# A change to a kernel

A Trainium2 kernel in raw Bass. Each change is traced through the code before it is run; then its result is given, and at the end why.

## The inputs

From the reference program:

~~~python
D_MODEL = 1024
BATCH = 1
SEQ = 128
DEPTH = 2
DEC_BATCH = 1
DEC_SEQ = 1024
PAST_LEN = 128
GRID_W = 64
GROUP_W = 256
D_MIX = 4 * GROUP_W
HEAD_DIM = 64
A_HEADS = 4
CHUNK = 128
C_Q_HEADS = 4
C_KV_HEADS = 2
C_GROUPS = C_Q_HEADS // C_KV_HEADS
WINDOW = 128
QBLK = 128
D_HEADS = 4
WIN_R = 8
WIN_C = 16
CONV_W = 3
ROPE_BASE = 10000.0
EPS = 1e-6
NEG = -1e30
SPLIT_SIZES = (GROUP_W, GROUP_W, GROUP_W,
               GROUP_W, GROUP_W, GROUP_W, GROUP_W,
               C_Q_HEADS * HEAD_DIM, C_KV_HEADS * HEAD_DIM, C_KV_HEADS * HEAD_DIM, GROUP_W,
               D_HEADS * HEAD_DIM, D_HEADS * HEAD_DIM, D_HEADS * HEAD_DIM, GROUP_W)
D_IN = 7 * GROUP_W + (C_Q_HEADS + 2 * C_KV_HEADS) * HEAD_DIM + GROUP_W + 3 * D_HEADS * HEAD_DIM + GROUP_W
kernel_name = 'hybrid_diffusion_denoise_step'
_drawn_inputs = setup_inputs
def setup_inputs(seed: int = 0) -> dict:
    key = jax.random.key(seed)
    ks = jax.random.split(key, 20)
    nrm = jax.random.normal
    f32 = jnp.float32
    return {
        'x_prompt': nrm(ks[0], (BATCH, SEQ, D_MODEL), f32),
        'x_sample': nrm(ks[1], (DEC_BATCH, DEC_SEQ, D_MODEL), f32),
        'cache_c_k': nrm(ks[2], (DEC_BATCH, DEPTH, PAST_LEN, C_KV_HEADS, HEAD_DIM), f32),
        'cache_c_v': nrm(ks[3], (DEC_BATCH, DEPTH, PAST_LEN, C_KV_HEADS, HEAD_DIM), f32),
        'cache_d_k': nrm(ks[4], (DEC_BATCH, DEPTH, PAST_LEN, D_HEADS, HEAD_DIM), f32),
        'cache_d_v': nrm(ks[5], (DEC_BATCH, DEPTH, PAST_LEN, D_HEADS, HEAD_DIM), f32),
        'c': nrm(ks[6], (DEC_BATCH, D_MODEL), f32),
        'c_ctx': nrm(ks[7], (D_MODEL,), f32),
        'norm_g': 1.0 + 0.02 * nrm(ks[8], (DEPTH, D_MODEL), f32),
        'w_mod': 0.5 * D_MODEL ** -0.5 * nrm(ks[9], (DEPTH, D_MODEL, 3 * D_MODEL), f32),
        'b_mod': 0.02 * nrm(ks[10], (DEPTH, 3 * D_MODEL), f32),
        'w_in': D_MODEL ** -0.5 * nrm(ks[11], (DEPTH, D_MODEL, D_IN), f32),
        'w_out': D_MIX ** -0.5 * nrm(ks[12], (DEPTH, D_MIX, D_MODEL), f32),
        'w_s': CHUNK ** -0.5 * nrm(ks[13], (DEPTH, A_HEADS, CHUNK, CHUNK), f32),
        'b_s': 1.0 + 0.02 * nrm(ks[14], (DEPTH, A_HEADS, CHUNK), f32),
        'w_conv': CONV_W ** -0.5 * nrm(ks[15], (DEPTH, CONV_W, GROUP_W), f32),
        'sink': 0.5 * nrm(ks[16], (DEPTH, C_Q_HEADS), f32),
        'rpb': 0.1 * nrm(ks[17], (DEPTH, D_HEADS, 2 * WIN_R - 1, 2 * WIN_C - 1), f32),
        'final_g': 1.0 + 0.02 * nrm(ks[18], (D_MODEL,), f32),
    }
def setup_inputs(seed=0):
    import zlib
    import numpy as np
    out = dict(_drawn_inputs(seed))
    spreads = {}
    factors = {'cache_c_k': 8.0,
     'cache_c_v': 7.693,
     'cache_d_k': 6.697,
     'cache_d_v': 5.416,
     'norm_g': 2.882,
     'b_s': 8.0,
     'sink': 64.0,
     'rpb': 64.0,
     'final_g': 2.874}
    for name, (base, spread) in spreads.items():
        noise = np.random.default_rng([zlib.crc32(name.encode()), seed]).standard_normal(out[name].shape)
        drawn = base * np.exp(spread * noise) if base else spread * noise
        out[name] = __import__('jax').numpy.asarray(drawn.astype(out[name].dtype))
    for name, factor in factors.items():
        out[name] = (out[name] * factor).astype(out[name].dtype)
    return out
~~~

## The kernel

This version passes the check below. Parts that the changes do not touch are left out, as marked.

~~~python
from contextlib import ExitStack
import numpy as np
import concourse.bass as bass
from concourse import mybir
F32 = mybir.dt.float32
F32R = mybir.dt.float32r
I32 = mybir.dt.int32
ALU = mybir.AluOpType
ACT = mybir.ActivationFunctionType
AX_X = mybir.AxisListType.X
P = 128
D_MODEL = 1024
DEPTH = 2
SEQ = 128
DEC_SEQ = 1024
T = DEC_SEQ + SEQ
KT = D_MODEL // P
CH = 384
NCH = T // CH
TT = T // P
LT = DEC_SEQ // P
GRID_W = 64
ROWS = DEC_SEQ // GRID_W
WIN_R = 8
WIN_C = 16
HEAD_DIM = 64
EPS = 1e-6
NEG = -1e30
SCALE = HEAD_DIM ** -0.5
ROPE_BASE = 10000.0
TILES = [("av", 0), ("av", 1), ("az", 0), ("au", 0), ("az", 1), ("au", 1),
# ... lines 32 to 34 left out
N_IN = len(TILES)
NO = {x: n for n, x in enumerate(TILES)}
N_TILES = N_IN + KT
COLUMNS = {"au": 0, "av": 256, "az": 512, "bb": 768, "bc": 1024, "bh": 1280, "bz": 1536, "cq": 1792,
           "ck": 2048, "cv": 2176, "cz": 2304, "dq": 2560, "dk": 2816, "dv": 3072, "dz": 3328}
C_HEADS = (0, 2, 1, 3)
COPIED = ("av", "bc", "cq", "ck", "cv", "dv", "dk", "dq")
RSQRT_MAGIC = 0x5F3759DF
QR, QC = 8, 16
KR, KC = QR + WIN_R // 2, 2 * WIN_C
BLK_R = P // KC
N_CG = GRID_W // QC
N_BLK = ROWS // BLK_R
BIAS_CLASS = (0, 1, 1, 2)
N_CLASS = 3
TABLES = 6
S_W = P + KR * KC
assert S_W == 512
def d_keys(i):
    rg, cg = divmod(i, N_CG)
    return (0, ROWS - KR)[rg], min(max(cg * QC - WIN_C // 2, 0), GRID_W - KC)
GROUPS = (("D", 0), ("C", 0), ("C", 1), ("D", 1))
UNITS = [(mixer, i, t, r) for mixer, t in GROUPS for i in range(LT + 1) for r in range(2)]
NU = len(UNITS)
GROUP_U = 2 * (LT + 1)
GROUP_P = LT + 1
def bias_table(u):
    _, i, t, r = UNITS[u]
    rg, cg = divmod(i, N_CG)
    return (((t * 2 + rg) * N_CLASS + BIAS_CLASS[cg]) * 2) + r
N_TABLES = 4 * 2 * N_CLASS
READERS = [[u for u in range(NU) if UNITS[u][0] == "D" and UNITS[u][1] < LT and bias_table(u) == m]
           for m in range(N_TABLES)]
def build(nc, xT, cond, w_mod, b_mod, norm_g, final_g, w_tiles, w_sT, b_s, w_conv, sink, rpb,
          cckT, ccv, cdkT, cdv, ident_c, rope_c, band_c, row_c, col_c, yT, sckT, scvT, sdkT, sdvT):
    with ExitStack() as ctx:
        def sb(name, shape, dt=F32):
            return ctx.enter_context(nc.sbuf_tensor(name, shape, dt))
        def sem(name):
            return ctx.enter_context(nc.semaphore(name))
        x_kept = nc.dram_tensor("x_kept", [P, KT, T], F32, kind="Internal").ap()
# ... lines 76 to 85 left out
        ident = sb("ident", [P, P])
        row_mask = sb("row_mask", [P, 2, KR])
        col_mask = sb("col_mask", [P, N_CLASS, KC])
        ck_c = sb("ck_c", [P, P])
        cv_c = sb("cv_c", [P, P])
        ck_d = sb("ck_d", [P, 2, P])
        mods = sb("mods", [P, DEPTH, 24, 2])
        mod = sb("mod", [P, 24, 2])
        layer_g = sb("layer_g", [P, DEPTH, KT])
        silu = sb("silu", [P, KT, 2])
        fin_g = sb("fin_g", [P, KT])
        conv_w = sb("conv_w", [P, 2, 3])
        sinks = sb("sinks", [P, 4])
        stat = sb("stat", [P, 4, 4])
        psum = ctx.enter_context(nc.psum_tensor("psum", [P, 8, 512], F32))
        qC, kC, qD, kD = (lambda t: slots[:, t]), slots[:, 2], (lambda t: slots[:, 3 + t]), (lambda t: slots[:, 5 + t])
# ... lines 102 to 105 left out
        V_CTX, V_CACHE = N_CG * N_BLK, N_CG * N_BLK + 1
        dv_kept = (slots[:, 3], slots[:, 10])
        flat_prob = prob[:, :, :].rearrange("p a n -> p (a n)")
# ... lines 109 to 120 left out
        BANK_A = 6
        LAT, CTX = slice(0, DEC_SEQ), slice(DEC_SEQ, T)
        def chunks(ap):
            return ap.rearrange("p (c n) -> p c n", c=NCH)
        def tile_read(eng, n):
            eng.wait_ge(set_free[n % 2], n // 2 + 1)
        def tile_psum(n):
            return psum[:, 3 * (n % 2):3 * (n % 2) + 3, 0:CH]
# ... lines 129 to 139 left out
        gate_start = sem("gate_start")
        stage = slots[:, :, :].rearrange("p a n -> p (a n)")
        MOD_W = 2 * D_MODEL
# ... lines 143 to 148 left out
        CONSTS = 7
        with nc.Block() as block:
            @block.sync
            def _(sp):
                sp.dma_start(cond_sb, cond).then_inc(consts_in, 16)
                sp.dma_start(ident[:, :], ident_c).then_inc(consts_in, 16)
                sp.dma_start(bmod_sb, b_mod).then_inc(consts_in, 16)
                sp.dma_start(layer_g[:, :, :], norm_g).then_inc(consts_in, 16)
# ... lines 157 to 169 left out
            def _(act):
                act.wait_ge(consts_in, 16 * CONSTS)
                nc.scalar.activation(tanh_c, cond_sb, ACT.Tanh, scale=0.5).then_inc(cond_tanh, 1)
                act.wait_ge(x_in, 16 * KT)
                nc.scalar.activation(squares, xy[:, 0], ACT.Square).then_inc(x_squared, 1)
                for k in range(1, KT):
                    if k > 1:
                        act.wait_ge(squares_added, k - 1)
                    nc.scalar.activation(square, xy[:, k], ACT.Square).then_inc(x_squared, 1)
# ... lines 179 to 195 left out
            def _(dve):
                step = [0]
                def own(ins):
                    ins.then_inc(pro_step, 1)
                    step[0] += 1
                def settle():
                    dve.wait_ge(pro_step, step[0])
                own(nc.vector.memset(silu_c, 0.0))
                nc.vector.memset(stat[:, :, 3], 1.0).then_inc(gate_start, 1)
                dve.wait_ge(cond_tanh, 1)
                settle()
                own(nc.vector.scalar_tensor_tensor(tanh_c, tanh_c, 1.0, cond_sb, ALU.add, ALU.mult))
                settle()
                nc.vector.tensor_scalar(silu_c[:, :, 0:2], tanh_c, 0.5, None, ALU.mult).then_inc(cond_ready, 1)
                nc.vector.tensor_scalar(silu[:, :, :], tanh_c, 0.5, None, ALU.mult).then_inc(gate_start, 1)
                for k in range(1, KT):
                    dve.wait_ge(x_squared, k + 1)
                    if k > 1:
                        dve.wait_ge(squares_added, k - 1)
                    nc.vector.tensor_tensor(squares, squares, square, ALU.add).then_inc(squares_added, 1)
                dve.wait_ge(consts_in, 16 * CONSTS)
                for cnd in range(2):
                    own(nc.vector.tensor_copy(mods[:, :, :, cnd], bmod_sb))
                settle()
                dve.wait_ge(wmod_used, KT)
                nc.vector.tensor_copy(modrow, psum[:, 0, :]).then_inc(modrow_ready, 1)
                dve.wait_ge(modT_ready, 1)
                src = psum[:, 4, :].rearrange("p (j q m) -> p q j m", j=4, q=4)
# ... lines 224 to 230 left out
        names = ["layer_in", "w_loaded0", "w_loaded1", "hi_ready", "lo_ready", "tile_done", "set_free0", "set_free1",
# ... lines 232 to 234 left out
                 "dv_natural", "swap_ready", "cos_ready", "rope_ready", "c_out", "v_out", "k_out",
                 "rope_in", "band_in", "cache0_in", "cache1_in", "bias_ready", "scores_ready", "biased",
                 "expd", "normed", "turned_a", "turned_b", "copied_a", "copied_b", "values_ready", "gated",
                 "y_hi_ready", "y_split", "y_last", "x_loaded0", "x_loaded1", "x_sq", "sq_added",
                 "act_step", "dve_step", "pool_step", "mix_in", "sink_put", "bc_used", "v1_turned",
                 "v1_natural", "chunk0_put", "chunk1_put", "zeros_put", "rstd_copied", "mod_in0", "mod_in1",
                 "mod_used", "mod_sum", "mod_read", "part_step", "bias_in0", "bias_in1", "bias_in2", "bias_in3", "bias_in4",
                 "bias_in5"]
        S = {n: sem(n) for n in names}
        nums = [S[n].num for n in names]
        layer_sems = range(min(nums), max(nums) + 1)
        assert len(layer_sems) == len(names)
        (layer_in, w_loaded0, w_loaded1, hi_ready, lo_ready, tile_done, set_free0, set_free1, ones_ready,
         sums_ready, diag_ready, rstd_ready, scaled, h_hi_ready, shifted, h_even, h_odd, mod_ready, x_saved,
         tanh_ready, av_turned, av_natural, av_normal, mixed, mix_read, ya_ready, cv_turned, cv_natural,
         dv_turned, dv_natural, swap_ready, cos_ready, rope_ready, c_out, v_out, k_out, rope_in, band_in,
         cache0_in, cache1_in, bias_ready, scores_ready, biased, expd, normed, turned_a, turned_b, copied_a,
         copied_b, values_ready, gated, y_hi_ready, y_split, y_last, x_loaded0, x_loaded1, x_sq, sq_added,
         act_step, dve_step, pool_step, mix_in, sink_put, bc_used, v1_turned, v1_natural,
         chunk0_put, chunk1_put, zeros_put, rstd_copied, mod_in0, mod_in1, mod_used,
         mod_sum, mod_read, part_step,
         bias_in0, bias_in1, bias_in2, bias_in3, bias_in4, bias_in5) = [S[n] for n in names]
        w_loaded = (w_loaded0, w_loaded1)
        set_free = (set_free0, set_free1)
        bias_in = (bias_in0, bias_in1, bias_in2, bias_in3, bias_in4, bias_in5)
        x_loaded = (x_loaded0, x_loaded1)
        diag = slots[:, 8].rearrange("p (t n) -> p t n", t=TT)
        ones = slots[:, 9, 0:P]
        RSTD_BANK = 3
        rstd_all = slots[:, 10]
        def norm_pe(pe):
            pe.wait_ge(ones_ready, 1)
            for t in range(TT):
                last = nc.tensor.matmul(psum[:, BANK_A, t:t + 1], squares[:, t * P:(t + 1) * P], ones[:, 0:1],
                                        start=True, stop=True)
            last.then_inc(sums_ready, 1)
            for t in range(TT):
                pe.wait_ge(diag_ready, t + 1)
                nc.tensor.matmul(psum[:, RSTD_BANK + t // 3, (t % 3) * P:(t % 3 + 1) * P], ones[:, :], diag[:, t],
                                 start=True, stop=True).then_inc(rstd_ready, 1)
        def rsqrt(own, settle, out, v, s0, s1):
            own(nc.vector.tensor_scalar(s0.bitcast(I32), v.bitcast(I32), 1, None, ALU.arith_shift_right))
# ... lines 277 to 288 left out
        def norm_dve(dve, own, settle):
            ms, rstd = small[:, 0, 0:TT], small[:, 1, 0:TT]
            nc.vector.memset(ones, 1.0).then_inc(ones_ready, 1)
            dve.wait_ge(sums_ready, 1)
            own(nc.vector.tensor_scalar(ms, psum[:, BANK_A, 0:TT], 1.0 / D_MODEL, EPS, ALU.mult, ALU.add))
            settle()
            rsqrt(own, settle, rstd, ms, small[:, 2, 0:TT], small[:, 3, 0:TT])
            for t in range(TT):
                nc.vector.tensor_scalar(diag[:, t], ident[:, :], rstd[:, t:t + 1], None, ALU.mult
                                        ).then_inc(diag_ready, 1)
        def pieces():
            return [(slice(0, 2), slice(0, CH), 0), (slice(2, 3), slice(0, DEC_SEQ - 2 * CH), 0),
                    (slice(2, 3), slice(DEC_SEQ - 2 * CH, CH), 1)]
        PARTS = ((LAT, 0), (CTX, 1))
        def c_keys(i):
            return [(i + d, at) for d, at in ((-1, 0), (0, P), (1, 3 * P)) if 0 <= i + d < LT]
        def base(u):
            return P if (UNITS[u][0] == "C" and UNITS[u][1] == 0) else 0
        def grid(ap):
            return ap[:, LAT].rearrange("p (r c) -> p r c", c=GRID_W)
        def queries(u):
            mixer, i, t, r = UNITS[u]
            half = slice(64 * r, 64 * r + 64)
            return (qC if mixer == "C" else qD)(t)[half, i * P:(i + 1) * P]
        def score_pieces(u):
            mixer, i, t, r = UNITS[u]
            half = slice(64 * r, 64 * r + 64)
            k = kC if mixer == "C" else kD(t)
            if i == LT:
                return [(k[half, CTX], 0, P)]
            if mixer == "C":
                off = base(u)
                return ([(k[half, j * P:(j + 1) * P], at - off, P) for j, at in c_keys(i)]
                        + [(ck_c[half, :], 2 * P - off, P)])
            row, col = d_keys(i)
            return [(ck_d[half, t, :], 0, P), (grid(k[half])[:, row:row + KR, col:col + KC], P, KR * KC)]
        def unit_width(u):
            return sum(w for _, _, w in score_pieces(u))
# ... lines 327 to 340 left out
        BLOCKS = [len(unit_values(u)) for u in range(NU)]
        def copies_a(u):
            return sum(n > 1 for n in BLOCKS[:u + 1])
        BANK_O, BANK_V = 6, 7
        LAYER_IN = 5
        def put_chunk(q, src, dst):
            col = d_keys(q)[1]
            return nc.gpsimd.tensor_copy(dst.rearrange("p (r c) -> p r c", c=KC), grid(src)[:, :, col:col + KC])
        CHUNK_W = N_BLK * P
        chunk0 = [probT[:, 0, :], probT[:, 1, :], flat_prob[:, 0:CHUNK_W], flat_prob[:, CHUNK_W:2 * CHUNK_W]]
        chunk1 = w_raw[:, 1].rearrange("p k n -> p (k n)")[:, 4 * P:4 * P + CHUNK_W]
        MOD_TILE, MOD_ROWS, THIRDS = 9, 2, 3
        mod_in = (mod_in0, mod_in1)
        mod_rows = (slots[:, 8, 0:D_MODEL], slots[:, 9, 0:D_MODEL])
        mod_part = (slots[:, 7, 0:D_MODEL], slots[:, 10, 0:D_MODEL])
        mod_sums = psum[:, BANK_V, 0:2 * KT]
        MOD_STEPS = THIRDS * KT // MOD_ROWS
        Y_SPLIT = {6: 0, 11: 1, 16: 2, 21: 3, GROUP_U + 8: 6, 2 * GROUP_U + 8: 4, 3 * GROUP_U + 8: 5}
        V1_STEPS = {GROUP_U + 6 + 2 * q: q for q in range(5)}
        W29_STEP = 3 * GROUP_U + 4
        Y_ORDER = list(Y_SPLIT.values()) + [7]
        with nc.Fori(0, DEPTH) as layer:
          with nc.Block() as block:
            @block.sync
            def _(sp):
                def load_weights(n):
                    sp.dma_start(w_raw[:, n % 2], w_tiles[layer, n]).then_inc(w_loaded[n % 2], 16)
                load_weights(0)
                load_weights(1)
                sp.dma_start(conv_w[:, :, :], w_conv[layer]).then_inc(layer_in, 16)
                sp.dma_start(sinks[:, :], sink[layer]).then_inc(layer_in, 16)
                sp.dma_start(ck_c[:, :], cckT[layer]).then_inc(layer_in, 16)
                sp.dma_start(cv_c[:, :], ccv[layer]).then_inc(layer_in, 16)
                sp.dma_start(ck_d[:, :, :], cdkT[layer]).then_inc(layer_in, 16)
                for k in range(KT):
                    sp.dma_start(x_kept[:, k], xy[:, k]).then_inc(x_saved, 16)
                sp.dma_start(wsT, w_sT[layer]).then_inc(mix_in, 16)
                sp.dma_start(bs, b_s[layer]).then_inc(mix_in, 16)
                sp.dma_start(flat_table[:, 0:2 * DEC_SEQ], rope_c).then_inc(rope_in, 16)
                def weights(lo, hi):
                    with sp.Fori(lo // 2, hi // 2) as pair:
                        for p in range(2):
                            sp.wait_ge(lo_ready, 2 * pair + p - 1)
                            sp.dma_start(w_raw[:, p], w_tiles[layer, 2 * pair + p]).then_inc(w_loaded[p], 16)
                def mod_loads(step):
                    for g in range(MOD_ROWS * step, MOD_ROWS * (step + 1)):
                        j, k = divmod(g, KT)
                        if g >= 2:
                            sp.wait_ge(mod_used, g - 1)
                        rows = (w_mod[layer, k * P:(k + 1) * P, MOD_W:] if j == 0
                                else w_mod[1, k * P:(k + 1) * P, (j - 1) * D_MODEL:j * D_MODEL])
                        sp.dma_start(mod_rows[g % 2], rows).then_inc(mod_in[g % 2], 16)
                weights(2, MOD_TILE + 1)
                sp.wait_ge(mixed, 6)
                sp.dma_start(vD[:, V_CACHE], cdv[layer, :, 0, :]).then_inc(cache0_in, 16)
                for n in range(MOD_TILE + 1, 24):
                    sp.wait_ge(lo_ready, n - 1)
# ... lines 398 to 405 left out
                def load_table(m):
                    if m >= TABLES:
                        sp.wait_ge(biased, READERS[m - TABLES][-1] + 1)
                    sp.dma_start(table[:, m % TABLES, P:S_W], rpb[layer, m]).then_inc(bias_in[m % TABLES], 16)
                sp.wait_ge(rope_ready, 3)
                for m in range(TABLES):
# ... lines 412 to 418 left out
                for _, what, m in sorted(steps):
                    if what == "table":
                        load_table(m)
                    elif what == "cache":
                        sp.wait_ge(values_ready, GROUP_P)
                        sp.dma_start(vD[:, V_CACHE], cdv[layer, :, 1, :]).then_inc(cache1_in, 16)
                    else:
                        sp.wait_ge(biased, 3 * GROUP_U)
# ... lines 427 to 444 left out
            def _(pool):
                def low_halves(lo, hi):
                    with pool.Fori(lo // 2, hi // 2) as pair:
                        for p in range(2):
                            pool.wait_ge(hi_ready, 2 * pair + p + 1)
                            nc.gpsimd.tensor_tensor(w_lo[:, p], w_raw[:, p], w_hi[:, p], ALU.subtract
                                                    ).then_inc(lo_ready, 1)
                def low_half(n):
                    pool.wait_ge(hi_ready, n + 1)
                    nc.gpsimd.tensor_tensor(w_lo[:, n % 2], w_raw[:, n % 2], w_hi[:, n % 2], ALU.subtract
                                            ).then_inc(lo_ready, 1)
# ... lines 456 to 476 left out
                def own(ins):
                    ins.then_inc(pool_step, 1)
                    step[0] += 1
                def settle():
                    pool.wait_ge(pool_step, step[0])
                pool.wait_ge(rope_ready, 3)
                nc.gpsimd.memset(table[:, :, 0:P], 0.0).then_inc(zeros_put, 1)
                def make_table(m):
                    tab = table[:, m % TABLES, P:S_W].rearrange("p (r c) -> p r c", c=KC)
                    rg, cls = m // (2 * N_CLASS) % 2, m // 2 % N_CLASS
                    rows = row_mask[:, rg, :].rearrange("p (r o) -> p r o", o=1).broadcast_to([P, KR, KC])
                    cols = col_mask[:, cls:cls + 1, :].broadcast_to([P, KR, KC])
                    pool.wait_ge(bias_in[m % TABLES], 16 * (m // TABLES + 1))
                    own(nc.gpsimd.tensor_tensor(tab, rows, tab, ALU.subtract))
                    settle()
                    nc.gpsimd.tensor_tensor(tab, tab, cols, ALU.add).then_inc(bias_ready, 1)
                def y_low(k):
                    pool.wait_ge(y_hi_ready, Y_ORDER.index(k) + 1)
                    nc.gpsimd.tensor_tensor(h_lo[:, k], xy[:, k], h_hi[:, k], ALU.subtract).then_inc(y_split, 1)
                def chunk_1(q):
                    if q >= 1:
                        pool.wait_ge(v1_turned, q)
                    put_chunk(q, dv_kept[1], chunk1).then_inc(chunk1_put, 1)
# ... lines 500 to 509 left out
            def _(act):
                def high_half(n):
                    act.wait_ge(w_loaded[n % 2], 16 * (n // 2 + 1))
                    if n >= 2:
                        act.wait_ge(tile_done, n - 1)
                    nc.scalar.copy(w_hi[:, n % 2], w_raw[:, n % 2]).then_inc(hi_ready, 1)
                high_half(0)
                nc.scalar.copy(mod[:, :, :], mods[:, layer]).then_inc(mod_ready, 1)
                high_half(1)
                for c in range(NCH):
# ... lines 520 to 535 left out
                def copy_chunk(q, bank, signal):
                    dst = vD[:, q * N_BLK:(q + 1) * N_BLK, :] if q < N_CG else vD[:, V_CTX:V_CTX + 1, :]
                    src = psum[:, bank, 0:N_BLK * P if q < N_CG else P].rearrange("p (b d) -> p b d", d=P)
                    nc.scalar.copy(dst, src).then_inc(signal, 1)
                def copy_turned(part, dst_of, count):
                    sem_in, sem_out = naturals[part]
                    for q in range(count):
                        act.wait_ge(sem_in, q + 1)
                        nc.scalar.copy(dst_of(q), psum[:, BANK_A + q % 2, 0:CH].rearrange("p (t d) -> p t d", t=3)
                                       ).then_inc(sem_out, 1)
# ... lines 546 to 548 left out
                for n, (part, t) in enumerate(TILES):
# ... lines 550 to 559 left out
                    elif part in COPIED:
# ... lines 561 to 569 left out
                        if part == "dk":
                            tile_read(act, NO["dz", 1])
                            act.wait_ge(c_out, 32)
                            act.wait_ge(cv_turned, 3)
                        if part == "dq":
                            act.wait_ge(dv_turned, N_CG + 1)
                            act.wait_ge(v_out, 32)
                        scale = -SCALE if part[1] == "q" else 1.0
                        if part == "dq":
# ... lines 579 to 587 left out
                            continue
                        nc.scalar.mul(chunks(dst), tile_psum(n), scale).then_inc(set_free[n % 2], 1)
                        if part in ("ck", "cv", "dv", "dk"):
                            tile_read(act, n)
                            out = {"ck": sckT[layer], "cv": scvT[layer], "dv": sdvT[layer, t],
                                   "dk": sdkT[layer, t]}[part]
                            done = {"dv": v_out, "dk": k_out}.get(part, c_out)
                            act.dma_start(out, dst[:, CTX]).then_inc(done, 16)
                    if (part, t) == ("au", 0):
                        copy_turned("av", two_tiles(vA), 6)
# ... lines 598 to 603 left out
                def exp_unit(u):
                    width = unit_width(u)
                    act.wait_ge(biased, u + 1)
                    if UNITS[u][0] == "C":
                        act.wait_ge(sink_put, u - GROUP_U + 1)
                        width += 1
                    row = prob[:, u % 3, 0:width]
                    nc.scalar.activation(row, row, ACT.Exp, scale=-1.0, bias=stat[:, u % 4, 0:1],
                                         accum_out=stat[:, u % 4, 1:2]).then_inc(expd, 1)
                def copy_probs(u):
                    n = BLOCKS[u] - 1
                    if n == 0:
                        return
                    act.wait_ge(turned_a, copies_a(u))
                    if u >= 2:
                        act.wait_ge(values_ready, u // 2)
                    nc.scalar.copy(probT[:, u % 2, 0:n * P], psum[:, 2 + 2 * (u % 2), 0:n * P]).then_inc(copied_a, 1)
                def y_high(k):
                    act.wait_ge(tile_done, N_IN)
                    if k < 2:
                        act.wait_ge(ya_ready, 6)
                    elif k < 4:
                        act.wait_ge(bc_used, k - 1)
                    else:
                        act.wait_ge(gated, GROUP_P * {6: 1, 4: 2, 5: 3, 7: 4}[k])
                    nc.scalar.copy(h_hi[:, k], xy[:, k]).then_inc(y_hi_ready, 1)
# ... lines 630 to 647 left out
                for f in range(KT):
# ... lines 649 to 652 left out
                    if f >= 2:
                        act.wait_ge(sq_added, f - 1)
                    nc.scalar.activation(dst, xy[:, f], ACT.Square).then_inc(x_sq, 1)
            @block.tensor
            def _(pe):
                norm_pe(pe)
                def products(p, k, order):
                    for w, h in ((w_hi, h_hi), (w_hi, h_lo), (w_lo, h_hi)):
                        for c in range(NCH):
                            last = nc.tensor.matmul(psum[:, 3 * p + c, 0:CH], w[:, p, k, :],
                                                    h[:, k, c * CH:(c + 1) * CH],
                                                    start=(k == order[0] and w is w_hi and h is h_hi),
                                                    stop=(k == order[-1] and w is w_lo))
                    return last
                def project_pair(pair, order=range(KT), until=None):
                    for p in range(2):
                        pe.wait_ge(lo_ready, 2 * pair + p + 1)
                        pe.wait_ge(set_free[p], pair)
                        for k in order:
                            if p == 0 and until:
                                until(k)
                            last = products(p, k, order)
                        last.then_inc(tile_done, 1)
                def project_first():
                    pe.wait_ge(lo_ready, 2)
                    pe.wait_ge(rstd_copied, NCH)
                    together = 5
                    for k in range(together):
                        pe.wait_ge(h_odd if k % 2 else h_even, k // 2 + 1)
                        for p in range(2):
                            products(p, k, range(KT))
                    for p in range(2):
                        for k in range(together, KT):
                            if p == 0:
                                pe.wait_ge(h_odd if k % 2 else h_even, k // 2 + 1)
                            last = products(p, k, range(KT))
                        last.then_inc(tile_done, 1)
                def project(lo, hi, order=range(KT)):
                    with pe.Fori(lo // 2, hi // 2) as pair:
                        project_pair(pair, order=order)
                def turn(src_of, count, tile, sem_out, sem_read):
                    tile_read(pe, tile - 1)
                    tile_read(pe, tile)
                    for q in range(count):
                        if q >= 2:
                            pe.wait_ge(sem_read, q - 1)
                        for i in range(3):
                            t = 3 * (q % 3) + i
                            last = nc.tensor.transpose(psum[:, BANK_A + q % 2, i * P:(i + 1) * P],
                                                       src_of(q // 3)[:, t * P:(t + 1) * P], ident[:, :])
                        last.then_inc(sem_out, 1)
                def turn_values(src, bank, signal):
                    for b in range(src.shape[-1] // P):
                        last = nc.tensor.transpose(psum[:, bank, b * P:(b + 1) * P], src[:, b * P:(b + 1) * P],
                                                   ident[:, :])
                    last.then_inc(signal, 1)
                def mod_sums_pe(j):
                    pe.wait_ge(mod_used, KT * (j + 1))
                    if j > 0:
                        pe.wait_ge(mod_read, j)
                    for f in range(KT):
                        for c in range(2):
                            last = nc.tensor.matmul(mod_sums[:, 2 * f + c:2 * f + c + 1],
                                                    mod_part[c][:, f * P:(f + 1) * P], stat[:, 0, 3:4],
                                                    start=True, stop=True, skip_group_check=True)
                    last.then_inc(mod_sum, 1)
                project_first()
                project(2, 4)
                turn(qD, 6, NO["av", 1], av_turned, av_natural)
                project(4, 8)
                pe.wait_ge(av_normal, 1)
                pe.wait_ge(mix_in, 32)
# ... lines 725 to 732 left out
                                                    vA[:, t, (2 * j + r) * 64:(2 * j + r + 1) * 64],
                                                    wsT[:, 2 * j + r, :], start=True, stop=True,
                                                    skip_group_check=True)
                    last.then_inc(mixed, 1)
                project(8, 14)
                pe.wait_ge(mix_read, 6)
                mod_sums_pe(0)
                project(14, 18)
                with pe.If(layer < DEPTH - 1):
                    mod_sums_pe(1)
                project(18, 22)
                with pe.If(layer < DEPTH - 1):
                    mod_sums_pe(2)
                    pe.wait_ge(mod_read, 3)
                turn(lambda j: kD(0), 3, NO["cv", 0], cv_turned, cv_natural)
                project(22, 26)
                pe.wait_ge(cv_natural, 3)
                tile_read(pe, NO["dv", 0])
                for q in range(N_CG + 1):
                    if q >= 2:
                        pe.wait_ge(dv_natural, q - 1)
                    if q < N_CG:
                        pe.wait_ge(chunk0_put, q + 1)
# ... lines 756 to 762 left out
                def scores(u):
                    if u >= 2:
                        pe.wait_ge(biased, u - 1)
                    for src, at, width in score_pieces(u):
                        last = nc.tensor.matmul(psum[:, u % 2, at:at + width], queries(u), src, start=True, stop=True,
                                                skip_group_check=True)
                    last.then_inc(scores_ready, 1)
# ... lines 770 to 815 left out
                def y_there(k):
                    if k == Y_ORDER[0]:
                        pe.wait_ge(y_split, KT - 1)
                    if k == Y_ORDER[-1]:
                        pe.wait_ge(y_last, 1)
# ... lines 821 to 823 left out
            def _(dve):
                told, pending = {}, {}
                def tell(ins, signal=dve_step, count=None):
                    ins.then_inc(signal, 1)
                    told[signal.name] = count or told.get(signal.name, 0) + 1
                    pending[signal.name] = (signal, told[signal.name])
                def settle():
                    for signal, count in pending.values():
                        dve.wait_ge(signal, count)
                    pending.clear()
# ... lines 834 to 836 left out
                def low(k):
                    dve.wait_ge(h_hi_ready, k + 1)
                    for cols, c in PARTS:
                        last = nc.vector.scalar_tensor_tensor(h_lo[:, k, cols], slots[:, k, cols],
                                                              mod[:, k, c:c + 1], h_hi[:, k, cols],
                                                              ALU.add, ALU.subtract)
                    last.then_inc(h_even, 1)
# ... lines 844 to 852 left out
                def y_of(part, t):
                    return xy[:, 2 * "abcd".index(part[0]) + t]
                def multiply(step):
                    for g in range(MOD_ROWS * step, MOD_ROWS * (step + 1)):
                        k = g % KT
                        dve.wait_ge(mod_in[g % 2], 16 * (g // 2 + 1))
                        for c in range(2):
                            if k == 0:
                                ins = nc.vector.tensor_scalar(mod_part[c], mod_rows[g % 2], silu[:, k, c:c + 1],
                                                              None, ALU.mult)
                            else:
                                ins = nc.vector.scalar_tensor_tensor(mod_part[c], mod_rows[g % 2],
                                                                     silu[:, k, c:c + 1], mod_part[c],
                                                                     ALU.mult, ALU.add)
                            tell(ins, part_step if c == 0 else mod_used)
                        settle()
                def read_third(j):
                    dve.wait_ge(mod_sum, j + 1)
                    dst = mod[:, 2 * KT:, :] if j == 0 else mods[:, 1, (j - 1) * KT:j * KT, :]
                    tell(nc.vector.tensor_tensor(dst, mod_sums.rearrange("p (f c) -> p f c", c=2), dst, ALU.add),
                         mod_read)
                    settle()
                    if j == 2:
                        for c in range(2):
                            tell(nc.vector.scalar_tensor_tensor(dst[:, :, c], dst[:, :, c], 1.0, layer_g[:, 1],
                                                                ALU.add, ALU.mult), part_step)
                        settle()
                n_tanh = 0
                n_rope = 0
                for n, (part, t) in enumerate(TILES):
                    y = y_of(part, t)
                    free = set_free[n % 2]
                    if (part, t) == ("az", 0):
                        dve.wait_ge(x_saved, 16 * KT)
                    if part[1] == "z":
                        dve.wait_ge(tanh_ready, n_tanh + 1)
                        th = kD(1 - n_tanh % 2) if part != "dz" else kD(1)
# ... lines 890 to 956 left out
                                tmp, psum[:, BANK_A + q % 2, 0:CH].rearrange("p (t n) -> p t n", t=3),
                                bs[:, j:j + 1, :].broadcast_to([P, 3, P]), ALU.add), mix_read)
                            settle()
                            yq = xy[:, j, c * CH:(c + 1) * CH].rearrange("p (t n) -> p t n", t=3)
                            tell(nc.vector.tensor_tensor(yq, yq, tmp, ALU.mult), ya_ready)
                    step = n - MOD_TILE
                    if 0 <= step <= MOD_STEPS:
                        j = step * MOD_ROWS // KT
                        settle()
                        if j == 1 and step * MOD_ROWS % KT == 0:
                            read_third(0)
                        if j == 0:
                            multiply(step)
                        else:
                            with dve.If(layer < DEPTH - 1):
                                if j > 1 and step * MOD_ROWS % KT == 0:
                                    read_third(j - 1)
                                if step < MOD_STEPS:
                                    multiply(step)
                settle()
                tell(nc.vector.tensor_scalar(sinks[:, :], sinks[:, :], -1.0, None, ALU.mult))
                settle()
                def bias_unit(u):
                    mixer, i, t, r = UNITS[u]
                    width = unit_width(u)
# ... lines 982 to 999 left out
                    nc.vector.tensor_tensor_reduce(out=row[:, 0:width], in0=psum[:, u % 2, 0:width], in1=bias,
                                                   scale=1.0, scalar=first, op0=ALU.add, op1=ALU.min,
                                                   accum_out=stat[:, u % 4, 0:1]).then_inc(biased, 1)
                def norm_unit(u):
                    width = unit_width(u)
                    dve.wait_ge(expd, u + 1)
                    tell(nc.vector.reciprocal(stat[:, u % 4, 2:3], stat[:, u % 4, 1:2]))
                    settle()
                    row = prob[:, u % 3, 0:width]
                    nc.vector.tensor_scalar(row, row, stat[:, u % 4, 2:3], None, ALU.mult).then_inc(normed, 1)
                def copy_probs(u):
                    b = BLOCKS[u] - 1
                    dve.wait_ge(turned_b, u + 1)
                    if u >= 2:
                        dve.wait_ge(values_ready, u // 2)
                    nc.vector.tensor_copy(probT[:, u % 2, b * P:(b + 1) * P], psum[:, 3 + 2 * (u % 2), 0:P]
                                          ).then_inc(copied_b, 1)
                def gate_pair(pair):
                    mixer, i, t, _ = UNITS[2 * pair]
                    dve.wait_ge(values_ready, pair + 1)
                    y, out = xy[:, (4 if mixer == "C" else 6) + t], psum[:, BANK_O, 0:P]
                    if mixer == "D" and i < LT:
                        rg, cg = divmod(i, N_CG)
                        y = grid(y)[:, rg * QR:(rg + 1) * QR, cg * QC:(cg + 1) * QC]
                        out = out.rearrange("p (r c) -> p r c", c=QC)
                    else:
                        y = y[:, i * P:(i + 1) * P]
                    nc.vector.scalar_tensor_tensor(y, out, 0.5, y, ALU.mult, ALU.mult).then_inc(gated, 1)
# ... lines 1028 to 1040 left out
                for f in range(KT):
# ... lines 1042 to 1051 left out
                    if f >= 2:
                        dve.wait_ge(x_sq, f)
                        if f >= 3:
                            dve.wait_ge(sq_added, f - 2)
                        nc.vector.tensor_tensor(squares, squares, square, ALU.add).then_inc(sq_added, 1)
                dve.wait_ge(x_sq, KT)
                dve.wait_ge(sq_added, KT - 2)
                nc.vector.tensor_tensor(squares, squares, square, ALU.add).then_inc(sq_added, 1)
          nc.all_engine_barrier(sems_to_clear=layer_sems)
        y_scaled = sem("y_scaled")
        y_out = sem("y_out")
        with nc.Block() as block:
            @block.sync
            def _(sp):
                for k in range(KT):
                    sp.wait_ge(y_scaled, k + 1)
                    sp.dma_start(yT[k], slots[:, k]).then_inc(y_out, 16)
                sp.wait_ge(y_out, 16 * KT)
            @block.tensor
            def _(pe):
                norm_pe(pe)
            @block.vector
            def _(dve):
                step = [0]
                def own(ins):
                    ins.then_inc(dve_step, 1)
                    step[0] += 1
                def settle():
                    dve.wait_ge(dve_step, step[0])
                norm_dve(dve, own, settle)
                dve.wait_ge(rstd_ready, TT)
# ... lines 1083 to 1088 left out
    ident = np.eye(P, dtype=f)
    half = HEAD_DIM // 4
# ... lines 1091 to 1112 left out
    return ident, rope, band, np.stack(row_masks, axis=1).astype(f), np.stack(col_masks, axis=1).astype(f)
# ... lines 1114 to 1127 left out
def kernel(x_prompt, x_sample, cache_c_k, cache_c_v, cache_d_k, cache_d_v, c, c_ctx, norm_g, w_mod, b_mod,
# ... lines 1129 to 1136 left out
    def heads_c(m, axis):
        parts = np.split(m, 4, axis=axis)
        return cat([parts[h] for h in C_HEADS], axis=axis)
    def columns(part, t):
        m = a["w_in"][:, :, COLUMNS[part]:COLUMNS[part] + (P if part in ("ck", "cv") else 2 * P)]
        if part in ("cq", "cz"):
            m = heads_c(m, 2)
        return m[:, :, t * P:(t + 1) * P]
    w_out_p = cat([a["w_out"][:, :512], heads_c(a["w_out"][:, 512:768], 1), a["w_out"][:, 768:]], axis=1)
    tiles = [columns(*x) for x in TILES] + [w_out_p[:, :, f * P:(f + 1) * P] for f in range(KT)]
    ident, rope, band, rows, cols = constants()
# ... lines 1148 to 1172 left out
    args = {k: nc.dram_tensor("in_" + k, v.shape, F32, kind="ExternalInput").ap() for k, v in data.items()}
    args |= {k: nc.dram_tensor("out_" + k, s, F32, kind="ExternalOutput").ap() for k, s in outs.items()}
# ... lines 1175 to 1181 left out
~~~

## The check

Each version is built for the chip and then run in the instruction-level simulator with its race detector on. The run must end, and the outputs must be finite and agree with the reference within bounds. A version can fail by a data race, a semaphore race, a deadlock, NaN or inf, wrong values, a read of memory that it has not written, or a refusal by the build. The simulator fills memory that was never written with NaN and refuses most reads of bytes that still belong to an earlier tile.

## Change 1, to the kernel above

~~~diff
--- before.py
+++ after.py
@@ -92,6 +92,7 @@
         mods = sb("mods", [P, DEPTH, 24, 2])
         mod = sb("mod", [P, 24, 2])
         layer_g = sb("layer_g", [P, DEPTH, KT])
+        ones_m = sb("ones_m", [P, 32])
         silu = sb("silu", [P, KT, 2])
         fin_g = sb("fin_g", [P, KT])
         conv_w = sb("conv_w", [P, 2, 3])
@@ -201,7 +202,7 @@
                 def settle():
                     dve.wait_ge(pro_step, step[0])
                 own(nc.vector.memset(silu_c, 0.0))
-                nc.vector.memset(stat[:, :, 3], 1.0).then_inc(gate_start, 1)
+                nc.vector.memset(ones_m[:, :], 1.0).then_inc(gate_start, 1)
                 dve.wait_ge(cond_tanh, 1)
                 settle()
                 own(nc.vector.scalar_tensor_tensor(tanh_c, tanh_c, 1.0, cond_sb, ALU.add, ALU.mult))
@@ -238,7 +239,7 @@
                  "y_hi_ready", "y_split", "y_last", "x_loaded0", "x_loaded1", "x_sq", "sq_added",
                  "act_step", "dve_step", "pool_step", "mix_in", "sink_put", "bc_used", "v1_turned",
                  "v1_natural", "chunk0_put", "chunk1_put", "zeros_put", "rstd_copied", "mod_in0", "mod_in1",
-                 "mod_used", "mod_sum", "mod_read", "part_step", "bias_in0", "bias_in1", "bias_in2", "bias_in3", "bias_in4",
+                 "mod_used", "mod_sum", "mod_copied", "mod_turned", "mod_read", "part_step", "bias_in0", "bias_in1", "bias_in2", "bias_in3", "bias_in4",
                  "bias_in5"]
         S = {n: sem(n) for n in names}
         nums = [S[n].num for n in names]
@@ -252,7 +253,7 @@
          copied_b, values_ready, gated, y_hi_ready, y_split, y_last, x_loaded0, x_loaded1, x_sq, sq_added,
          act_step, dve_step, pool_step, mix_in, sink_put, bc_used, v1_turned, v1_natural,
          chunk0_put, chunk1_put, zeros_put, rstd_copied, mod_in0, mod_in1, mod_used,
-         mod_sum, mod_read, part_step,
+         mod_sum, mod_copied, mod_turned, mod_read, part_step,
          bias_in0, bias_in1, bias_in2, bias_in3, bias_in4, bias_in5) = [S[n] for n in names]
         w_loaded = (w_loaded0, w_loaded1)
         set_free = (set_free0, set_free1)
@@ -353,8 +354,9 @@
         mod_in = (mod_in0, mod_in1)
         mod_rows = (slots[:, 8, 0:D_MODEL], slots[:, 9, 0:D_MODEL])
         mod_part = (slots[:, 7, 0:D_MODEL], slots[:, 10, 0:D_MODEL])
-        mod_sums = psum[:, BANK_V, 0:2 * KT]
+        mod_row = flat_prob[:, 2 * CHUNK_W:3 * CHUNK_W]
         MOD_STEPS = THIRDS * KT // MOD_ROWS
+        SUM_TILES, TURN_TILES = (13, 17, 21), (15, 19, 23)
         Y_SPLIT = {6: 0, 11: 1, 16: 2, 21: 3, GROUP_U + 8: 6, 2 * GROUP_U + 8: 4, 3 * GROUP_U + 8: 5}
         V1_STEPS = {GROUP_U + 6 + 2 * q: q for q in range(5)}
         W29_STEP = 3 * GROUP_U + 4
@@ -706,16 +708,24 @@
                         last = nc.tensor.transpose(psum[:, bank, b * P:(b + 1) * P], src[:, b * P:(b + 1) * P],
                                                    ident[:, :])
                     last.then_inc(signal, 1)
-                def mod_sums_pe(j):
+                def mod_sums(j):
                     pe.wait_ge(mod_used, KT * (j + 1))
                     if j > 0:
+                        pe.wait_ge(mod_copied, j)
+                    for q in range(4):
+                        c, half = divmod(q, 2)
+                        last = nc.tensor.matmul(psum[32 * q:32 * q + 32, BANK_V, :], ones_m[:, :],
+                                                mod_part[c][:, half * 512:(half + 1) * 512],
+                                                start=True, stop=True, skip_group_check=True)
+                    last.then_inc(mod_sum, 1)
+                def mod_turn(j):
+                    pe.wait_ge(mod_copied, j + 1)
+                    if j > 0:
                         pe.wait_ge(mod_read, j)
-                    for f in range(KT):
-                        for c in range(2):
-                            last = nc.tensor.matmul(mod_sums[:, 2 * f + c:2 * f + c + 1],
-                                                    mod_part[c][:, f * P:(f + 1) * P], stat[:, 0, 3:4],
-                                                    start=True, stop=True, skip_group_check=True)
-                    last.then_inc(mod_sum, 1)
+                    for f in range(4):
+                        last = nc.tensor.transpose(psum[:, BANK_O, f * P:(f + 1) * P], mod_row[:, f * P:(f + 1) * P],
+                                                   ident[:, :])
+                    last.then_inc(mod_turned, 1)
                 project_first()
                 project(2, 4)
                 turn(qD, 6, NO["av", 1], av_turned, av_natural)
@@ -736,17 +746,29 @@
                     last.then_inc(mixed, 1)
                 project(8, 14)
                 pe.wait_ge(mix_read, 6)
-                mod_sums_pe(0)
-                project(14, 18)
+                mod_sums(0)
+                project(14, 16)
+                mod_turn(0)
+                project(16, 18)
                 with pe.If(layer < DEPTH - 1):
-                    mod_sums_pe(1)
-                project(18, 22)
+                    mod_sums(1)
+                project(18, 20)
                 with pe.If(layer < DEPTH - 1):
-                    mod_sums_pe(2)
+                    mod_turn(1)
+                project(20, 22)
+                with pe.If(layer < DEPTH - 1):
+                    mod_sums(2)
+                    pe.wait_ge(mod_read, 2)
+                    pe.wait_ge(mod_copied, 3)
+                pe.wait_ge(mod_read, 1)
+                turn(lambda j: kD(0), 3, NO["cv", 0], cv_turned, cv_natural)
+                project(22, 24)
+                pe.wait_ge(cv_natural, 3)
+                with pe.If(layer < DEPTH - 1):
+                    mod_turn(2)
+                project(24, 26)
+                with pe.If(layer < DEPTH - 1):
                     pe.wait_ge(mod_read, 3)
-                turn(lambda j: kD(0), 3, NO["cv", 0], cv_turned, cv_natural)
-                project(22, 26)
-                pe.wait_ge(cv_natural, 3)
                 tile_read(pe, NO["dv", 0])
                 for q in range(N_CG + 1):
                     if q >= 2:
@@ -866,11 +888,17 @@
                                                                      ALU.mult, ALU.add)
                             tell(ins, part_step if c == 0 else mod_used)
                         settle()
+                def copy_third(j):
+                    dve.wait_ge(mod_sum, j + 1)
+                    nc.vector.tensor_copy(mod_row, psum[:, BANK_V, :]).then_inc(mod_copied, 1)
                 def read_third(j):
-                    dve.wait_ge(mod_sum, j + 1)
+                    dve.wait_ge(mod_turned, j + 1)
                     dst = mod[:, 2 * KT:, :] if j == 0 else mods[:, 1, (j - 1) * KT:j * KT, :]
-                    tell(nc.vector.tensor_tensor(dst, mod_sums.rearrange("p (f c) -> p f c", c=2), dst, ALU.add),
-                         mod_read)
+                    sums = psum[:, BANK_O, :].rearrange("p (f q m) -> p q f m", f=4, q=4)
+                    for c in range(2):
+                        to = dst[:, :, c].rearrange("p (h f) -> p h f", h=2)
+                        tell(nc.vector.tensor_tensor(to, sums[:, 2 * c:2 * c + 2, :, 0], to, ALU.add),
+                             part_step if c == 0 else mod_read)
                     settle()
                     if j == 2:
                         for c in range(2):
@@ -880,6 +908,10 @@
                 n_tanh = 0
                 n_rope = 0
                 for n, (part, t) in enumerate(TILES):
+                    if n == SUM_TILES[2]:
+                        settle()
+                        with dve.If(layer < DEPTH - 1):
+                            copy_third(2)
                     y = y_of(part, t)
                     free = set_free[n % 2]
                     if (part, t) == ("az", 0):
@@ -960,19 +992,25 @@
                             yq = xy[:, j, c * CH:(c + 1) * CH].rearrange("p (t n) -> p t n", t=3)
                             tell(nc.vector.tensor_tensor(yq, yq, tmp, ALU.mult), ya_ready)
                     step = n - MOD_TILE
-                    if 0 <= step <= MOD_STEPS:
-                        j = step * MOD_ROWS // KT
+                    if 0 <= step < MOD_STEPS:
                         settle()
-                        if j == 1 and step * MOD_ROWS % KT == 0:
-                            read_third(0)
-                        if j == 0:
+                        if step < MOD_STEPS // THIRDS:
                             multiply(step)
                         else:
+                            if n == SUM_TILES[0]:
+                                copy_third(0)
+                            if n == TURN_TILES[0]:
+                                read_third(0)
                             with dve.If(layer < DEPTH - 1):
-                                if j > 1 and step * MOD_ROWS % KT == 0:
-                                    read_third(j - 1)
-                                if step < MOD_STEPS:
-                                    multiply(step)
+                                if n == SUM_TILES[1]:
+                                    copy_third(1)
+                                if n == TURN_TILES[1]:
+                                    read_third(1)
+                                multiply(step)
+                    if n == TURN_TILES[2]:
+                        settle()
+                        with dve.If(layer < DEPTH - 1):
+                            read_third(2)
                 settle()
                 tell(nc.vector.tensor_scalar(sinks[:, :], sinks[:, :], -1.0, None, ALU.mult))
                 settle()
~~~

### Trace

**Step 1. The diff in order.**
- New SBUF tile `ones_m` [128, 32] F32, 128 bytes per partition.
- The prologue memset that signals `gate_start` now fills `ones_m` instead of `stat[:, :, 3]`.
- Two layer semaphores are added, `mod_copied` and `mod_turned`, in the name list and in the unpacking.
- `mod_sums` as a PSUM slice goes. `mod_row = flat_prob[:, 1024:1536]` comes, with `SUM_TILES` (13, 17, 21) and `TURN_TILES` (15, 19, 23).
- PE: `mod_sums(j)` does four matmuls into bank 7, one per quadrant. `mod_turn(j)` does four transposes into bank 6.
- PE schedule: the projections are split, and the sums, turns and cv turn are interleaved.
- DVE: `copy_third` moves bank 7 to `mod_row`. `read_third` reads bank 6 in two adds, signalling `part_step`, then `mod_read`.
- DVE loop: `copy_third(2)` is placed before body 21, `read_third(2)` after body 23, and the others inside the step code.

**Step 2. Operands and arithmetic.** `CHUNK_W` = `N_BLK`·P = 4·128 = 512. The stationary `ones_m` is [128, 32], the moving operand is 512 wide, and the output starts at partition 32q in one bank: q = 0, 1, 2, 3 gives 0, 32, 64, 96. That fits one 2 KiB bank, and the quadrants' zero regions are separate. After the transposes, column f·128 + 32q + m of bank 6 holds `mod_row[32q+m, f*128+p]`. With q = 2c + half, the sum for column block half·4 + f lands in `sums[:, 2c+half, f, 0]`, and `to` is rearranged "(h f)", so the indices agree. `ones_m` is filled under that name in the prologue, well before mod_sums(0). The values come out right.

**Step 3. `stat[:, 0, 3:4]`.** Its printed reader was the removed matmul. Part of the prologue is left out, so another reader cannot be excluded from the print; none appears.

**Step 4. `mod_row` bytes.** Does `chunk0` overlap? It uses `flat_prob[:, 0:512]` and `[:, 512:1024]`, while `mod_row` starts at 1024. Disjoint. The declaration of `prob` and the definition of `tmp` are left out.

**Step 5. First third, layer 0.** DVE steps 0 to 3 (n = 9 to 12) take `mod_used` to 8. PE, after `project(8, 14)`, waits for `mix_read` 6 and `mod_used` 8, then writes bank 7. At n = 13, `copy_third(0)` waits for `mod_sum` 1, and `multiply(4)` overwrites `mod_part` only after it, so PE has finished reading. PE runs `project(14, 16)`, which needs tiles 12 and 13 freed, then `mod_turn(0)` on `mod_copied` 1. At n = 15, `read_third(0)` waits for `mod_turned` 1. Nothing PE needs there lies behind that DVE wait.

**Step 6. Middle and last thirds, layer 0.** `copy_third(1)` at n = 17 overwrites `mod_row` after `read_third(0)` waited for `mod_turned` 1, so PE's transposes are done. `mod_turn(1)` waits for `mod_copied` 2 and `mod_read` 1, which frees bank 6. `copy_third(2)` before body 21 needs `mod_sum` 3. PE gets there after `project(20, 22)`, needing tiles 18 and 19 freed and `mod_used` 24 from n = 20. No cycle appears here.

**Step 7. The cv turn in banks 6 and 7.** Before it, PE waits for `mod_read` 2 and `mod_copied` 3 under the If, and `mod_read` 1 outside. In layer 1 bank 7 was last read by `copy_third(0)`, covered by the `mod_copied` wait in `mod_turn(0)`. Could the earlier `pe.wait_ge(cv_natural, 3)`, now before `project(24, 26)`, deadlock against ScalarE? `turn` at q = 2 already waits for `cv_natural` 1, so ScalarE must be in that copy loop before tile 22; its remaining two copies need only transposes that PE issues in `turn`. The order is safe. `mod_turn(2)` then finds bank 6 free, and the dv turns wait for `mod_read` 3 in layer 0.

**Step 8. Counting `part_step`.** `tell` counts in Python: `told[signal.name] = count or told.get(signal.name, 0) + 1`, and `settle` emits `dve.wait_ge(signal, count)`. A `tell` traced inside `dve.If` raises the Python count once, whether or not the block runs. Does any signal told inside the If get waited for outside it?

Formerly `read_third(0)` told only `mod_read`, giving 1, at n = 13, outside the If and before any `mod_read` told inside. Now its c = 0 add tells `part_step`, and `multiply` also tells `part_step` for c = 0.

By hand:
- n = 9 to 12, outside the If: two g per step, so told `part_step` = 8.
- n = 13, step 4: `copy_third(0)` is outside. `multiply(4)` inside the If tells `part_step` 9 and 10.
- n = 14, step 5: `multiply(5)` inside tells 11 and 12.
- n = 15, step 6: `read_third(0)` is called before `with dve.If(layer < DEPTH - 1)`. Its c = 0 add is told as 13, and its `settle()` emits a wait for `part_step` ≥ 13.

Layer 0: the If bodies run, the semaphore really is 12 before the add and 13 after, and the wait passes.

Layer 1: `nc.all_engine_barrier(sems_to_clear=layer_sems)` has cleared it. The If bodies at n = 13 and 14 are skipped. Eight increments come from n = 9 to 12, and the c = 0 add makes 9. The wait asks for 13.

**Step 9. Can anything else bring the four missing increments?** The printed tellers of `part_step` are `multiply`, the c = 0 add and the j = 2 scaling, all on DVE. DVE is stopped at that wait, so its later increments cannot come, and the multiplies are conditional on layer 0. Lines 834 to 836 and 890 to 956 are left out; the printed `tell` carries no correction for the If, and the call passes no `count`. The Trainium skill's debugging page names an unsatisfiable semaphore wait as a usual kernel-level cause of a hang, and this has that form.

**Step 10. Consequence.** The `mod_read` increment is attached to an add issued before the settle, so PE may go past `pe.wait_ge(mod_read, 1)`. DVE reads no further tile after n = 15, however. PE needs the sets that DVE frees and then stops, and the closing barrier of layer 1 is never reached.

**Step 11. Weighing.** Layer 0's buffers, banks and waits closed in steps 2 to 7, apart from the left-out uses of `prob` and `stat`. The miscount of step 8 is met on every schedule in the second trip of `nc.Fori(0, DEPTH)`: a wait for 13 where 9 can arrive. The forecast is a hang on VectorE in layer 1, inside `read_third(0)`.

Verdict before the run: it deadlocks (chance of passing: 4 in 100).

### Result

The version deadlocked.

~~~text
DeadlockException: Deadlock detected!
simulate(): machine quiescent with 5 timeline(s) still parked — deadlock:
  Core 0: DVE waits for an instruction of its own.
  The program has branches, so an instruction said to be still to come may never run.
  Core 0: DVE is stuck at I-5301 (EventSemaphore, just before kernel.py:886): part_step (Sem191) is 9 and must be >= 13. DVE I-5202 (TensorScalarPtr, kernel.py:883) adds 1 on each pass of its loop, and DVE is stuck in that loop at I-5301; 28 more instructions would add to it.
  Core 0: PL is stuck at I-780 (EventSemaphore, just before kernel.py:471): swap_ready (Sem144) is 0 and must be >= 1. DVE I-5318 (StreamShuffle, kernel.py:956) adds 1 on each pass of its loop, and DVE is stuck in that loop at I-5301; 2 more instructions would add to it.
  Core 0: PE is stuck at I-2812 (EventSemaphore, just before kernel.py:664): lo_ready (Sem118) is 19 and must be >= 20. PL I-745 (TensorTensor, kernel.py:456) adds 1 on each pass of its loop, and PL is stuck in that loop at I-780; 15 more instructions would add to it.
  Core 0: SP is stuck at I-6584 (FusedRegOps, just before kernel.py:369): lo_ready (Sem118) is 19 and must be >= 20. PL I-745 (TensorTensor, kernel.py:456) adds 1 on each pass of its loop, and PL is stuck in that loop at I-780; 15 more instructions would add to it.
  Core 0: ACT is stuck at I-1126 (EventSemaphore, just before kernel.py:591): tile_done (Sem119) is 19 and must be >= 20. PE I-1830 (Matmult, kernel.py:664) adds 1 on each pass of its loop, and PE is stuck in that loop at I-2812; 25 more instructions would add to it.
~~~

## Trying a fix

Step 8 found this: DVE's `part_step` is 9 against 13, layer 1 having skipped four increments of `multiply`; the other four stalls follow. Both adds of `read_third` need a signal told unconditionally before any If: `mod_read`, two per third, with PE's waits doubled. `dve_step` would move the slip.

~~~diff
--- before.py
+++ after.py
@@ -722,5 +722,5 @@
                     pe.wait_ge(mod_copied, j + 1)
                     if j > 0:
-                        pe.wait_ge(mod_read, j)
+                        pe.wait_ge(mod_read, 2 * j)
                     for f in range(4):
                         last = nc.tensor.transpose(psum[:, BANK_O, f * P:(f + 1) * P], mod_row[:, f * P:(f + 1) * P],
@@ -759,7 +759,7 @@
                 with pe.If(layer < DEPTH - 1):
                     mod_sums(2)
-                    pe.wait_ge(mod_read, 2)
+                    pe.wait_ge(mod_read, 4)
                     pe.wait_ge(mod_copied, 3)
-                pe.wait_ge(mod_read, 1)
+                pe.wait_ge(mod_read, 2)
                 turn(lambda j: kD(0), 3, NO["cv", 0], cv_turned, cv_natural)
                 project(22, 24)
@@ -769,5 +769,5 @@
                 project(24, 26)
                 with pe.If(layer < DEPTH - 1):
-                    pe.wait_ge(mod_read, 3)
+                    pe.wait_ge(mod_read, 6)
                 tile_read(pe, NO["dv", 0])
                 for q in range(N_CG + 1):
@@ -899,5 +899,5 @@
                         to = dst[:, :, c].rearrange("p (h f) -> p h f", h=2)
                         tell(nc.vector.tensor_tensor(to, sums[:, 2 * c:2 * c + 2, :, 0], to, ALU.add),
-                             part_step if c == 0 else mod_read)
+                             mod_read)
                     settle()
                     if j == 2:
~~~

In both layers the settle of `read_third(0)` now waits for `mod_read` 2, which its own two adds bring; later tells of `mod_read` and `part_step` are waited for only inside the If. PE's waits become 2, 4 and 6, so both reads of bank 6 are covered. The risks are a left-out waiter on `mod_read`, and a fault in the rest of layer 1 or in left-out uses of `prob` that the stall hid. Chance of passing: 87 in 100.

The patched version passed the check.

The run confirms the count in both layers: `read_third(0)` waits for two `mod_read` increments that its own adds bring. The patch cures the fault and gives up no part of the change; it was not run on a chip. Only the call for j = 0, outside the If, needed another signal. "`dve_step` would move the slip" is true only if j = 1 and 2 told it too; for j = 0 alone it would not.

## Why change 1 failed

The rule comes from the printed `tell` and `settle`: the count is kept while the program is built, so a wait outside a runtime If must not include tells traced inside it. In the passing kernel `read_third(0)` told only `mod_read`, before any conditional tell of it, which protected these lines. A chip would hang on the same unsatisfiable wait (not run).

The trace in hindsight. The forecast was right. Step 8 decided it, and the message confirmed both of its counts.

Step 10 is wrong about how PE stops. "PE needs the sets that DVE frees and then stops": the message has PE parked on `lo_ready`, 19 of 20, because Pool waits for `swap_ready` from DVE. "PE may go past `pe.wait_ge(mod_read, 1)`": that wait follows `project(20, 22)`, and PE is parked before it, so it never reaches it.

Steps 3, 4 and 9 leaned on left-out lines. The message bears out step 9. The patched version passes with the same buffers and the same order of work, which settles the doubts about `prob` and `stat` for the simulator only.

To carry over. When a change adds or moves a tell or a wait in or around a runtime If, take each later wait outside the If and recount its build-time total against the increments that arrive in a pass that skips the If.
